# A change to a kernel

A Trainium2 kernel in Tile for eight cores. Each change is traced through the code before it is run; then its result is given, and at the end why.

## The inputs

From the reference program:

~~~python
D_MODEL = 1024
BATCH = 1
SEQ = 256
DEPTH = 1
HEAD_DIM = 64
H_SB = 6
H_MOBA = 5
H_DSA = 5
W_SB = H_SB * HEAD_DIM
W_MOBA = H_MOBA * HEAD_DIM
W_DSA = H_DSA * HEAD_DIM
MOBA_BLOCK = 256
MOBA_TOPK = 3
MOBA_Q_CHUNK = 64
DSA_TOPK_MAX = 256
IDX_HEADS = 8
IDX_DIM = 64
Q_BLOCK = 128
D_FF = -(-8 * D_MODEL // (3 * 256)) * 256
N_BRANCH = 3
D_IN = 3 * W_SB + 3 * W_MOBA + 3 * W_DSA + IDX_HEADS * IDX_DIM + IDX_DIM + IDX_HEADS + N_BRANCH * D_MODEL
RMS_EPS = 1e-6
NEG_BIG = -1e30
ALIBI_HEADS = H_MOBA + H_DSA
kernel_name = "hybrid_sb_moba_dsa_adaln_sandwich"
_drawn_inputs = setup_float32
def setup_float32(seed: int = 0) -> dict:
    key = jax.random.key(0)
    ks = jax.random.split(key, 16)
    nrm = lambda k, shape, s: jax.random.normal(k, shape, jnp.float32) * s
    L, D = DEPTH, D_MODEL
    return {
        "x": nrm(ks[0], (BATCH, SEQ, D), 1.0),
        "c": nrm(ks[1], (BATCH, D), 1.0),
        "w_ada": nrm(ks[2], (L, D, 6 * D), 0.5 * D ** -0.5),
        "b_ada": nrm(ks[3], (L, 6 * D), 0.01),
        "g_pre_mix": 1.0 + nrm(ks[4], (L, D), 0.02),
        "g_post_mix": 1.0 + nrm(ks[5], (L, D), 0.02),
        "w_in": nrm(ks[6], (L, D, D_IN), D ** -0.5),
        "b_gate": nrm(ks[7], (L, N_BRANCH * D), 0.01),
        "w_proj_sb": nrm(ks[8], (L, W_SB, D), W_SB ** -0.5),
        "w_proj_moba": nrm(ks[9], (L, W_MOBA, D), W_MOBA ** -0.5),
        "w_proj_dsa": nrm(ks[10], (L, W_DSA, D), W_DSA ** -0.5),
        "w_o": nrm(ks[11], (L, D, D), D ** -0.5),
        "g_pre_ffn": 1.0 + nrm(ks[12], (L, D), 0.02),
        "g_post_ffn": 1.0 + nrm(ks[13], (L, D), 0.02),
        "w_up": nrm(ks[14], (L, D, 2 * D_FF), D ** -0.5),
        "w_down": nrm(ks[15], (L, D_FF, D), D_FF ** -0.5),
    }
def setup_float32(seed=0):
    import zlib
    import numpy as np
    out = dict(_drawn_inputs(seed))
    spreads = {}
    factors = {'b_ada': 2.875,
     'g_pre_mix': 2.873,
     'g_post_mix': 8.0,
     'b_gate': 21.505,
     'g_pre_ffn': 22.579,
     'g_post_ffn': 33.176}
    for name, (base, spread) in spreads.items():
        noise = np.random.default_rng([zlib.crc32(name.encode()), seed]).standard_normal(out[name].shape)
        drawn = base * np.exp(spread * noise) if base else spread * noise
        out[name] = __import__('jax').numpy.asarray(drawn.astype(out[name].dtype))
    for name, factor in factors.items():
        out[name] = (out[name] * factor).astype(out[name].dtype)
    return out
def setup_inputs():
    return {k: jnp.asarray(v).astype(jnp.bfloat16) for k, v in setup_float32(0).items()}
~~~

## The kernel

This version passes the check below.

~~~python
import numpy as np
from concourse import mybir
import concourse.bass as bass
A = mybir.AluOpType
F = mybir.ActivationFunctionType
X = mybir.AxisListType.X
BF = mybir.dt.bfloat16
F32 = mybir.dt.float32
G8 = [list(range(8))]
ALL = ("core_a", "core_b", "hbm")
NEG = -1e30
def input_shard_spec():
    return {
        "c": (None, ALL),
        "w_ada": (None, ALL, None),
        "w_proj_sb": (None, None, ALL),
        "w_proj_moba": (None, None, ALL),
        "w_proj_dsa": (None, None, ALL),
        "w_o": (None, ALL, None),
        "w_down": (None, ALL, None),
    }
def _consts():
    import ml_dtypes
    bf = ml_dtypes.bfloat16
    q = np.arange(256)[:, None]
    k = np.arange(256)[None, :]
    strict = np.where(k < q, 0.0, 1.0)
    causal = np.where(k <= q, 0.0, 1.0)
    sl = (2.0 ** (-8.0 * np.arange(1, 11) / 10)).astype(np.float32)
    per = np.zeros(16, np.float32)
    per[6:11] = sl[0::2]
    per[11:16] = sl[1::2]
    al = np.zeros((32, 768), np.float32)
    r = per.copy()
    for i in range(3):
        p = r.astype(bf).astype(np.float32)
        al[i, 0:512] = np.repeat(p, 32)
        r = r - p
    al[0:3, 512:768] = np.arange(256, dtype=np.float32)[None]
    rep = NEG * np.tile(np.eye(32, dtype=np.float32), (1, 4))
    shared = np.concatenate([al, rep], 1)
    return np.concatenate([strict, causal, np.tile(shared, (8, 1))], 1).astype(np.float32).astype(bf)
def kernel(tc, ins, outs):
    with tc.manual_schedule():
        _body(tc, ins, outs)
def _body(tc, ins, outs):
    nc = tc.nc
    V, S, T, P = nc.vector, nc.scalar, nc.tensor, nc.gpsimd
    consts_d = nc.inline_tensor(_consts(), name="constsc")
    w_in = ins["w_in"][0]
    SYNC = mybir.DependencyInfo(mybir.DependencyClass.Sync, mybir.DependencyReason.DATA)
    def after(inst, on):
        tc.add_manual_dep(inst.ins, on.ins.name, SYNC, reason="pace")
    with tc.sbuf_pool(name="sb", bufs=1) as sb, tc.psum_pool(name="ps", bufs=1) as psp:
        n = [0]
        def t(shape, dt=F32, name=None):
            n[0] += 1
            return sb.tile(shape, dt, name=name or f"t{n[0]}")
        B = [psp.tile([128, 512], F32, name=f"bank{i}") for i in range(8)]
        x = t([128, 2, 1024], BF, "x")
        cc_ = t([128, 1], BF, "cc_")
        wa = t([128, 2048], BF, "wa")
        xo = t([128, 256], BF, "xo")
        wixk = t([128, 8, 72], BF, "wixk")
        wixq = t([128, 8, 512], BF, "wixq")
        prmA = t([56, 128], BF, "prmA")
        prmB = t([27, 128], BF, "prmB")
        cst = t([32, 1408], BF, "cst")
        mk = cst[:, 0:512].rearrange("p (a k) -> p a k", a=2)
        alib = cst[0:3, 512:1280]
        rep = cst[:, 1280:1408]
        msel = t([32, 256], BF, "msel")
        wqkv = t([128, 8, 384], BF, "wqkv")
        wg = t([128, 8, 3, 128], BF, "wg")
        wp = t([128, 8, 128], BF, "wp")
        wo = t([128, 1024], BF, "wo")
        wa2 = t([128, 4096], BF, "wa2")
        wup = t([128, 8, 2, 352], BF, "wup")
        wd = t([128, 3, 1024], BF, "wd")
        wz = t([128, 512], BF, "wz")
        idf = t([128, 128], F32, "idf")
        idb = t([128, 128], BF, "idb")
        onesf = t([128, 256], F32, "onesf")
        eps = t([128, 1], F32, "eps")
        G4 = t([128, 128], F32, "G4")
        repT = t([128, 32], F32, "repT")
        modp = t([128, 16], F32, "modp")
        modall = t([128, 8, 16], F32, "modall")
        modp2 = [t([128, 16], F32, f"modp2{i}") for i in range(2)]
        modall2 = [t([128, 8, 16], F32, f"modall2{i}") for i in range(2)]
        kixo = t([128, 32], F32, "kixo")
        kix = t([128, 8, 32], F32, "kix")
        ko = t([128, 256], BF, "ko")
        kall = t([128, 8, 256], BF, "kall")
        vo = t([128, 256], BF, "vo")
        vall = t([128, 8, 256], BF, "vall")
        qs = t([128, 8, 2, 32], BF, "qs")
        qall = t([128, 8, 64], BF, "qall")
        oT = [t([128, 4, 32], BF, f"oT{i}") for i in range(2)]
        oall = [t([128, 4, 8, 32], BF, f"oall{i}") for i in range(2)]
        yp = [t([128, 8, 32, 4], BF, f"yp{i}") for i in range(2)]
        yr = [t([128, 8, 128], BF, f"yr{i}") for i in range(2)]
        h2 = [t([128, 4, 32], BF, f"h2{i}") for i in range(2)]
        h2all = [t([128, 4, 8, 32], BF, f"h2all{i}") for i in range(2)]
        zp = [t([128, 8, 32, 4], BF, f"zp{i}") for i in range(2)]
        zr = [t([128, 8, 128], BF, f"zr{i}") for i in range(2)]
        fo = t([128, 256], BF, "fo")
        foall = t([128, 8, 256], BF, "foall")
        def load(out, in_, on=None):
            d = nc.sync.dma_start(out=out, in_=in_)
            if on is not None:
                after(d, on)
            return d
        xsrc = ins["x"][0].rearrange("(t p) d -> p t d", p=128)
        wqix = w_in[:, 3072:3584].rearrange("(k p) n -> p k n", p=128)
        load(x[:, 0, :], xsrc[:, 0, :])
        nc.scalar.dma_start(out=cc_[:], in_=ins["c"][0].rearrange("(p o) -> p o", o=1))
        load(x[:, 1, :], xsrc[:, 1, :])
        pid = nc.sync.partition_id()
        load(xo[:], ins["x"][0, bass.ds(pid * 32, 32), :].rearrange("r (a c) -> (r a) c", a=4))
        for i in range(2):
            nc.scalar.dma_start(out=wa[:, 1024 * i:1024 * i + 1024], in_=ins["w_ada"][0, :, 1024 * i:1024 * i + 1024])
        S.preload_act_table_set("natural_log_exp_and_others")
        load(prmA[0:48, :], ins["b_ada"][0].rearrange("(r p) -> r p", p=128))
        load(prmA[48:56, :], ins["g_pre_mix"][0].rearrange("(r p) -> r p", p=128))
        load(wixk[:], w_in[:, 3584:3656].rearrange("(k p) n -> p k n", p=128))
        load(wixq[:, 0:2, :], wqix[:, 0:2, :])
        V.memset(wz[:], 0.0)
        P.memset(eps[:], 1e-6)
        P.memset(idf[:], 1.0)
        P.affine_select(out=idf[:], in_=idf[:], pattern=[[1, 128]], compare_op=A.is_equal, fill=0.0, base=0, channel_multiplier=-1)
        P.tensor_copy(idb[:], idf[:])
        P.memset(G4[:], 1.0)
        g4 = G4[:].rearrange("p (g a) -> p g a", a=4)
        P.affine_select(out=g4, in_=g4, pattern=[[-4, 32], [0, 4]], compare_op=A.is_ge, fill=0.0, base=0, channel_multiplier=1)
        P.affine_select(out=g4, in_=g4, pattern=[[4, 32], [0, 4]], compare_op=A.is_ge, fill=0.0, base=3, channel_multiplier=-1)
        P.memset(onesf[:], 1.0)
        P.memset(qs[:], 0.0)
        def warm(k, b=7):
            for _ in range(k):
                T.matmul(B[b][:], wz[:, 0:128], wz[:], start=True, stop=True)
        with tc.collective(
            replica_groups=G8, sems=16,
            shared_outs=[modall[:], modall2[0][:], modall2[1][:], kix[:], kall[:], vall[:], qall[:], oall[0][:], oall[1][:], yr[0][:], yr[1][:], h2all[0][:], h2all[1][:], zr[0][:], zr[1][:], foall[:]],
        ) as cc:
            ns = [0]
            def send(*pairs, **kw):
                i = ns[0]
                ns[0] += 1
                inc = 0
                for dst, src, kw in pairs:
                    inc += cc.remote_dma_broadcast_einops(dst, src, remote_sem=cc.sems[i], **kw)
                cc.wait_inc(cc.sems[i], inc, acquire=[p[0] for p in pairs])
            AG2 = dict(repeat="R p f -> S p R f")
            AG3 = dict(repeat="R p c f -> S p c R f")
            A2A = dict(rearrange="R p S f -> S p R f")
            warm(9)
            e = t([128, 1])
            S.activation(e[:], cc_[:], F.Exp, scale=-1.0)
            ss = t([128, 2])
            ssb = t([128, 2])
            sq = t([128, 1024])
            sq2 = t([128, 1024])
            S.activation(sq[:], x[:, 0, :], F.Square, accum_out=ss[:, 0:1])
            S.activation(sq[:, 0:512], x[:, 1, 0:512], F.Square, accum_out=ssb[:, 0:1])
            V.tensor_scalar(out=e[:], in0=e[:], scalar1=1.0, scalar2=None, op0=A.add)
            V.reciprocal(e[:], e[:])
            ca = t([128, 1])
            V.tensor_tensor(out=ca[:], in0=e[:], in1=cc_[:], op=A.mult)
            chl = t([128, 2], BF)
            V.tensor_copy(chl[:, 0:1], ca[:])
            V.tensor_tensor(out=chl[:, 1:2], in0=ca[:], in1=chl[:, 0:1], op=A.subtract)
            V.scalar_tensor_tensor(out=sq2[:, 0:512], in0=x[:, 1, 512:1024], scalar=1.0, in1=x[:, 1, 512:1024], op0=A.mult, op1=A.mult, accum_out=ssb[:, 1:2])
            V.tensor_tensor(out=ss[:, 1:2], in0=ssb[:, 0:1], in1=ssb[:, 1:2], op=A.add)
            sso = t([128, 1])
            V.scalar_tensor_tensor(out=sq2[:, 512:768], in0=xo[:], scalar=1.0, in1=xo[:], op0=A.mult, op1=A.mult, accum_out=sso[:])
            rst = t([128, 2])
            S.activation(rst[:], ss[:], F.Ln, scale=1.0 / 1024, bias=eps[:])
            S.activation(rst[:], rst[:], F.Exp, scale=-0.5)
            D = t([128, 3, 2, 128], BF, "D")
            def diag_hi(i, r):
                S.activation(D[:, i, 0, :], idf[:], F.Copy, scale=r)
            def diag_lo(i, r):
                return V.scalar_tensor_tensor(out=D[:, i, 1, :], in0=idf[:], scalar=r, in1=D[:, i, 0, :], op0=A.mult, op1=A.subtract)
            diag_hi(1, rst[:, 1:2])
            pm = B[4]
            for j in range(16):
                T.matmul(pm[:, 2 * j:2 * j + 2], wa[:, 128 * j:128 * j + 128], chl[:], start=True, stop=True)
            T.matmul(B[5][:, 0:1], G4[:], sso[:], start=True, stop=True)
            warm(2)
            rso = t([128, 1])
            S.activation(rso[:], B[5][:, 0:1], F.Ln, scale=1.0 / 1024, bias=eps[:])
            S.activation(rso[:], rso[:], F.Exp, scale=-0.5)
            diag_hi(2, rso[:])
            modi = V.tensor_reduce(out=modp[:], in_=pm[:, 0:32].rearrange("p (j two) -> p j two", two=2), axis=X, op=A.add)
            V.tensor_scalar(out=D[:, 0, 0, :], in0=idb[:], scalar1=rst[:, 0:1], scalar2=None, op0=A.mult)
            send((modall[:], modp[:], AG2))
            lo0 = diag_lo(0, rst[:, 0:1])
            diag_lo(2, rso[:])
            diag_lo(1, rst[:, 1:2])
            V.tensor_reduce(out=repT[:], in_=idf[:].rearrange("p (m q) -> p q m", m=4), axis=X, op=A.add)
            load(wixq[:, 2:4, :], wqix[:, 2:4, :], lo0)
            load(wixq[:, 4:8, :], wqix[:, 4:8, :])
            load(prmB[24:27, :], ins["b_gate"][0].rearrange("(b r) -> b r", b=3)[:, bass.ds(pid * 128, 128)])
            for i, nm in enumerate(["g_post_mix", "g_pre_ffn", "g_post_ffn"]):
                load(prmB[8 * i:8 * i + 8, :], ins[nm][0].rearrange("(r p) -> r p", p=128))
            load(cst[:], consts_d[bass.ds(pid * 32, 32), :])
            def xt(tt, j0, j1):
                for j in range(j0, j1):
                    o = (j % 2) * 256 + tt * 128
                    for hl in range(2):
                        T.matmul(B[j // 2][:, o:o + 128], x[:, tt, 128 * j:128 * j + 128], D[:, tt, hl, :], start=(hl == 0), stop=(hl == 1))
            xt(0, 0, 8)
            prmT = t([128, 83], F32, "prmT")
            T.matmul(B[5][:, 128:184], prmA[:], idb[0:56, 0:56], start=True, stop=True)
            S.copy(prmT[:, 0:56], B[5][:, 128:184])
            for j in range(2):
                for hl in range(2):
                    T.matmul(B[6][:, 128 * j:128 * j + 128], xo[:, 128 * j:128 * j + 128], D[:, 2, hl, :], start=(hl == 0), stop=(hl == 1))
            xt(1, 0, 8)
            warm(3)
            m16 = t([128, 16], F32, "m16")
            V.tensor_reduce(out=m16[:], in_=modall[:].rearrange("p r f -> p f r"), axis=X, op=A.add)
            V.tensor_tensor(out=m16[:], in0=m16[:], in1=prmT[:, 0:16], op=A.add)
            a1 = t([128, 8], F32, "a1")
            V.scalar_tensor_tensor(out=a1[:], in0=m16[:, 8:16], scalar=1.0, in1=prmT[:, 48:56], op0=A.add, op1=A.mult)
            def ja(ap):
                return ap.rearrange("p (a j) -> p j a", j=2)
            ho = t([128, 8, 32], F32, "ho")
            V.tensor_tensor(out=ho[:].rearrange("p (j a) r -> p j r a", j=2), in0=B[6][:, 0:256].rearrange("p (j r a) -> p j r a", j=2, a=4), in1=ja(a1[:]).unsqueeze(2).broadcast_to([128, 2, 32, 4]), op=A.mult)
            V.tensor_tensor(out=ho[:].rearrange("p (j a) r -> p j a r", j=2), in0=ho[:].rearrange("p (j a) r -> p j a r", j=2), in1=ja(m16[:, 0:8]).unsqueeze(3).broadcast_to([128, 2, 4, 32]), op=A.add)
            hown = t([128, 8, 2, 32], BF, "hown")
            V.tensor_copy(hown[:, :, 0, :], ho[:])
            V.tensor_tensor(out=hown[:, :, 1, :], in0=ho[:], in1=hown[:, :, 0, :], op=A.subtract)
            hT = t([128, 8, 256], BF, "hT")
            def hchunk(j, eng):
                src = B[j // 2][:, (j % 2) * 256:(j % 2) * 256 + 256]
                if eng is S:
                    return S.activation(hT[:, j, :], src, F.Identity, scale=a1[:, j:j + 1], bias=m16[:, j:j + 1])
                return V.tensor_scalar(out=hT[:, j, :], in0=src, scalar1=a1[:, j:j + 1], scalar2=m16[:, j:j + 1], op0=A.mult, op1=A.add)
            for j in range(6):
                hch = hchunk(j, S)
            hchunk(6, V)
            korder = [2 * a + j for j in range(2) for a in range(4)]
            for i, k in enumerate(korder):
                for d in range(2):
                    T.matmul(B[4][64 * d:64 * d + 64, 0:64], wixk[:, k, 0:64], hown[:, i, :, :].rearrange("p a b -> p (a b)"), start=(i == 0), stop=(i == 7), tile_position=(0, 64 * d))
            kixi = V.tensor_reduce(out=kixo[:], in_=B[4][:, 0:64].rearrange("p (a b) -> p b a", a=2), axis=X, op=A.add)
            send((kix[:], kixo[:], AG2))
            hchunk(7, V)
            for i, k in enumerate(korder):
                for a in range(2):
                    T.matmul(B[5][0:32, 64:72], hown[:, i, a, :], wixk[:, k, 64:72], start=(i == 0 and a == 0), stop=(i == 7 and a == 1))
            w32 = t([32, 8], F32, "w32")
            S.copy(w32[:], B[5][0:32, 64:72])
            for m in range(4):
                for i, k in enumerate(korder):
                    T.matmul(B[6][:, 64 * m:64 + 64 * m], wixq[:, k, 128 * m:128 * m + 128], hown[:, i, :, :].rearrange("p a b -> p (a b)"), start=(i == 0), stop=(i == 7))
            qix = t([128, 4, 32], F32, "qix")
            V.tensor_reduce(out=qix[:], in_=B[6][:, 0:256].rearrange("p (m a b) -> p m b a", m=4, a=2), axis=X, op=A.add)
            for m in range(4):
                T.matmul(B[5][32 * m:32 * m + 32, 128:130], idf[0:32, 0:32], w32[:, 2 * m:2 * m + 2], start=True, stop=True, tile_position=(0, 32 * m))
            wv = t([128, 2], F32, "wv")
            S.copy(wv[:], B[5][:, 128:130])
            lw = t([128, 2, 32], F32, "lw")
            for par in range(2):
                V.tensor_scalar(out=lw[:, par, :], in0=repT[:], scalar1=wv[:, par:par + 1], scalar2=None, op0=A.mult)
            T.matmul(B[7][:, 0:27], prmB[:], idb[0:27, 0:27], start=True, stop=True)
            S.copy(prmT[:, 56:83], B[7][:, 0:27])
            for j in range(3):
                for i in range(2):
                    h = pid * 2 + i
                    ge6 = h >= 6
                    ge11 = h >= 11
                    base = h * 64 + ge6 * 768 + ge11 * 640
                    step = 384 - ge6 * 64
                    load(wqkv[:, :, j * 128 + i * 64: j * 128 + i * 64 + 64],
                         w_in[:, bass.ds(base + step * j, 64)].rearrange("(k p) n -> p k n", p=128), kixi if (i, j) == (0, 1) else None)
            wada2 = ins["w_ada"][0, :, 2048:6144]
            def load_wg(b, on=None):
                load(wg[:, :, b, :], w_in[:, bass.ds(pid * 128 + (3656 + 1024 * b), 128)].rearrange("(k p) n -> p k n", p=128), on)
            load_wg(0)
            load(wa2[:, 0:1024], wada2[:, 0:1024])
            kixf = kix[:].rearrange("p r f -> p (r f)")
            pl = [B[4][:, 0:256], B[5][:, 0:256]]
            for m in range(4):
                for par in range(2):
                    T.matmul(pl[par][32 * m:32 * m + 32, :], qix[64 * par:64 * par + 64, m, :], kixf[64 * par:64 * par + 64, :], start=True, stop=True, tile_position=(64 * par, 32 * m))
            warm(2)
            rl = t([128, 2, 256], F32, "rl")
            S.activation(rl[:, 0, :], pl[0], F.Relu)
            V.tensor_scalar(out=rl[:, 1, :], in0=pl[1], scalar1=0.0, scalar2=None, op0=A.max)
            for par in range(2):
                T.matmul(B[6][0:32, 0:256], lw[:, par, :], rl[:, par, :], start=(par == 0), stop=(par == 1))
            work = t([32, 256], F32, "work")
            V.scalar_tensor_tensor(out=work[:], in0=mk[:, 1, :], scalar=NEG, in1=B[6][0:32, 0:256], op0=A.mult, op1=A.add)
            m8 = t([32, 8], F32, "m8")
            def top_a():
                V.max(out=m8[:], in_=work[:])
            def top_b():
                return V.match_replace(out=work[:], in_to_replace=m8[:], in_values=work[:], imm_value=-3e38)
            for j in range(2):
                for k in range(8):
                    T.matmul(B[j][:, 0:256], wqkv[:, k, 128 * j:128 * j + 128], hT[:, k, :], start=(k == 0), stop=(k == 7))
            for tt in range(2):
                for k in range(8):
                    T.matmul(B[2][:, 128 * tt:128 * tt + 128], hT[:, k, 128 * tt:128 * tt + 128], wqkv[:, k, 256:384], start=(k == 0), stop=(k == 7))
            for i in range(2):
                S.activation(qs[64 * i:64 * i + 64, :, i, :], B[0][64 * i:64 * i + 64, 0:256].rearrange("p (s f) -> p s f", s=8), F.Copy, scale=0.125)
            S.copy(ko[:], B[1][:, 0:256])
            send((qall[:], qs[:].rearrange("p s i f -> p s (i f)"), A2A), (kall[:], ko[:], AG2))
            S.preload_act_table_set("softplus")
            vi = S.copy(vo[:], B[2][:, 0:256])
            send((vall[:], vo[:], AG2))
            for _ in range(6):
                top_a()
                top_b()
            kx = alib[:, 512:768]
            msk = [mk[:, 0, :], mk[:, 1, :], msel[:]]
            sc = [B[3][:, 0:256], B[4][:, 0:256], B[5][:, 0:256], B[6][:, 0:256]]
            def scores(t4):
                first = True
                if t4 > 0:
                    T.matmul(sc[t4], alib[:, 128 * t4:128 * t4 + 128], kx, start=True, stop=False)
                    first = False
                for j in range(4):
                    h = 4 * t4 + j
                    R, i = h // 2, h % 2
                    T.matmul(sc[t4][32 * j:32 * j + 32, :], qall[:, R, 32 * i:32 * i + 32], kall[:, R, :], start=first, stop=False, tile_position=(0, 32 * j))
            def masks(t4, parts):
                for j0, j1, m in parts:
                    T.matmul(sc[t4][32 * j0:32 * j1, :], rep[:, 32 * j0:32 * j1], msk[m], start=False, stop=True, tile_position=(0, 32 * j0))
            pt = [t([128, 256], BF, f"p{i}") for i in range(4)]
            PT = [t([128, 2, 128], BF, f"PT{i}") for i in range(4)]
            ptb = [B[0][:, 0:256], B[1][:, 0:256], B[0][:, 256:512], B[1][:, 256:512]]
            po = [B[2][:, 256:384], B[3][:, 256:384]]
            li = t([128, 4], F32, "li")
            nm = t([128, 4], F32, "nm")
            dg = t([128, 4, 128], BF, "dg")
            P.memset(li[0:64, 1:2], 1.0)
            def smax(t4, r0):
                V.tensor_reduce(out=nm[r0:128, t4:t4 + 1], in_=sc[t4][r0:128, :], axis=X, op=A.max, negate=True)
            def sexp(t4, r0):
                S.activation(pt[t4][r0:128, :], sc[t4][r0:128, :], F.Exp, bias=nm[r0:128, t4:t4 + 1], accum_out=li[r0:128, t4:t4 + 1])
            def sdiag(t4):
                V.reciprocal(li[:, t4:t4 + 1], li[:, t4:t4 + 1])
                V.tensor_scalar(out=dg[:, t4, :], in0=idb[:], scalar1=li[:, t4:t4 + 1], scalar2=None, op0=A.mult)
            def ptmm(t4):
                m = idb[:] if t4 == 0 else dg[:, t4, :]
                for kb in range(2):
                    T.matmul(ptb[t4][:, 128 * kb:128 * kb + 128], pt[t4][:, 128 * kb:128 * kb + 128], m, start=True, stop=True)
            def ptcopy(t4, eng):
                o = PT[t4][:].rearrange("p a b -> p (a b)")
                if eng is S:
                    S.copy(o, ptb[t4])
                else:
                    V.tensor_copy(o, ptb[t4])
            def pvmm(t4):
                for j in range(4):
                    h = 4 * t4 + j
                    R, i = h // 2, h % 2
                    for kb in range(2):
                        c0 = 128 * kb + 64 * i
                        T.matmul(po[t4 // 2][64 * i:64 * i + 64, 32 * (R % 4):32 * (R % 4) + 32], vall[:, R, c0:c0 + 64], PT[t4][:, kb, 32 * j:32 * j + 32], start=(kb == 0), stop=(kb == 1), tile_position=(0, 64 * i))
            hb = t([128, 3], F32, "hb")
            P.tensor_scalar(out=hb[:], in0=prmT[:, 80:83], scalar1=0.5, scalar2=None, op0=A.mult)
            gt = t([128, 3, 256], F32, "gt")
            pgs = [B[7][:, 0:256], B[1][:, 256:512], B[2][:, 0:256]]
            def gate(b):
                for k in range(8):
                    T.matmul(pgs[b], wg[:, k, b, :], hT[:, k, :], start=(k == 0), stop=(k == 7))
            def gtanh(b):
                S.activation(gt[:, b, :], pgs[b], F.Tanh, bias=hb[:, b:b + 1], scale=0.5)
            load_wg(1, vi)
            load_wg(2)
            load(wp[:, 0:3, :], ins["w_proj_sb"][0].rearrange("(k p) n -> p k n", p=128))
            load(wp[:, 3:5, :], ins["w_proj_moba"][0, 0:256].rearrange("(k p) n -> p k n", p=128))
            load(wp[0:64, 5, :], ins["w_proj_moba"][0, 256:320])
            load(wp[64:128, 5, :], ins["w_proj_dsa"][0, 0:64])
            load(wp[:, 6:8, :], ins["w_proj_dsa"][0, 64:320].rearrange("(k p) n -> p k n", p=128))
            load(wo[:], ins["w_o"][0])
            load(wa2[:, 1024:2048], wada2[:, 1024:2048])
            gate(0)
            scores(0)
            masks(0, [(0, 4, 0)])
            scores(1)
            masks(1, [(0, 2, 0), (2, 4, 1)])
            scores(2)
            scores(3)
            masks(2, [(0, 3, 1)])
            sp = [t([128, 256], F32, f"sp{i}") for i in range(2)]
            zc = [t([128, 256], F32, f"zc{i}") for i in range(2)]
            rc = [t([128, 256], F32, f"rc{i}") for i in range(2)]
            S.activation(sp[0][:], sc[0], F.Softplus)
            S.activation(sp[1][0:64, :], sc[1][0:64, :], F.Softplus)
            S.copy(zc[0][:], sc[0])
            S.copy(zc[1][0:64, :], sc[1][0:64, :])
            S.preload_act_table_set("exp_and_others")
            def scan(i, r1):
                V.tensor_tensor_scan(out=rc[i][0:r1, ::-1], data0=onesf[0:r1, :], data1=sp[i][0:r1, ::-1], initial=0.0, op0=A.mult, op1=A.add)
            def subz(i, r1):
                P.tensor_tensor(out=rc[i][0:r1, :], in0=zc[i][0:r1, :], in1=rc[i][0:r1, :], op=A.subtract)
            top_a()
            scan(0, 128)
            subz(0, 128)
            top_b()
            top_a()
            scan(1, 64)
            subz(1, 64)
            top_b()
            V.scalar_tensor_tensor(out=msel[:], in0=work[:], scalar=-2e38, in1=mk[:, 1, :], op0=A.is_gt, op1=A.max)
            smax(1, 64)
            gate(1)
            gtanh(0)
            S.activation(pt[0][:], rc[0][:], F.Exp)
            S.activation(pt[1][0:64, :], rc[1][0:64, :], F.Exp)
            ptmm(0)
            ptcopy(0, S)
            pvmm(0)
            gtanh(1)
            masks(2, [(3, 4, 2)])
            masks(3, [(0, 4, 2)])
            gate(2)
            sexp(1, 64)
            smax(2, 0)
            smax(3, 0)
            sexp(2, 0)
            sdiag(1)
            sexp(3, 0)
            sdiag(2)
            ptmm(1)
            ptcopy(1, S)
            ptmm(2)
            sdiag(3)
            ptcopy(2, S)
            pvmm(1)
            ptmm(3)
            pvmm(2)
            ptcopy(3, V)
            S.copy(oT[0][:].rearrange("p a b -> p (a b)"), po[0])
            send((oall[0][:], oT[0][:], AG3))
            pvmm(3)
            o2 = V.tensor_copy(oT[1][:].rearrange("p a b -> p (a b)"), po[1])
            send((oall[1][:], oT[1][:], AG3))
            gtanh(2)
            S.preload_act_table_set("natural_log_exp_and_others")
            def mod_part(bank, i):
                for j in range(16):
                    T.matmul(bank[:, 2 * j:2 * j + 2], wa2[:, 128 * (16 * i + j):128 * (16 * i + j) + 128], chl[:], start=True, stop=True)
                V.tensor_reduce(out=modp2[i][:], in_=bank[:, 0:32].rearrange("p (j two) -> p j two", two=2), axis=X, op=A.add)
                send((modall2[i][:], modp2[i][:], AG2))
            m32 = t([128, 32], F32, "m32")
            m32t = t([128, 4, 16], F32, "m32t")
            vec = t([128, 3, 8], F32, "vec")
            bc = t([128, 3, 2, 32, 4], F32, "bc")
            row = t([128, 3, 256], F32, "row")
            def mod_sum(i):
                a_ = modall2[i]
                m_ = m32[:, 16 * i:16 * i + 16]
                P.tensor_tensor(out=m32t[:], in0=a_[:, 0:4, :], in1=a_[:, 4:8, :], op=A.add)
                P.tensor_tensor(out=m32t[:, 0:2, :], in0=m32t[:, 0:2, :], in1=m32t[:, 2:4, :], op=A.add)
                P.tensor_tensor(out=m_, in0=m32t[:, 0, :], in1=m32t[:, 1, :], op=A.add)
                P.tensor_tensor(out=m_, in0=m_, in1=prmT[:, 16 + 16 * i:32 + 16 * i], op=A.add)
            def rowbc(v_):
                for j in range(2):
                    P.tensor_copy(bc[:, v_, j, :, :], ja(vec[:, v_, :])[:, j, :].unsqueeze(1).broadcast_to([128, 32, 4]))
            def rowvec(v_, bank, eng=S):
                for j in range(2):
                    T.matmul(bank[:, 128 * j:128 * j + 128], bc[:, v_, j, :, :].rearrange("p r a -> p (r a)"), idf[:], start=True, stop=True)
                if eng is S:
                    S.copy(row[:, v_, :], bank[:, 0:256])
                else:
                    V.tensor_copy(row[:, v_, :], bank[:, 0:256])
            mod_part(B[0], 0)
            mod_sum(0)
            P.tensor_tensor(out=vec[:, 0, :], in0=m32[:, 0:8], in1=prmT[:, 56:64], op=A.mult)
            rowbc(0)
            def load_up(g, kh, on=None):
                load(wup[:, 4 * kh:4 * kh + 4, g, :], ins["w_up"][0, 512 * kh:512 * kh + 512, bass.ds(pid * 352 + g * 2816, 352)].rearrange("(k p) n -> p k n", p=128), on)
            load(wa2[:, 2048:4096], wada2[:, 2048:4096], o2)
            load_up(0, 0)
            load_up(0, 1)
            groups = [
                [(0, 0, 128), (1, 0, 128), (2, 0, 128)],
                [(3, 0, 128), (4, 0, 128), (5, 0, 64)],
                [(5, 64, 128), (6, 0, 128), (7, 0, 128)],
            ]
            pb = [B[1][:, 0:256], B[5][:, 0:256], B[6][:, 0:256]]
            def proj(b, i):
                c, r0, r1 = groups[b][i]
                T.matmul(pb[b], wp[r0:r1, c, :], oall[c // 4][r0:r1, c % 4, :, :].rearrange("p r f -> p (r f)"), start=(i == 0), stop=(i == 2))
            mg = [t([128, 256], BF, f"mg{b}") for b in range(3)]
            mt = [t([128, 256], BF, f"mt{b}") for b in range(3)]
            for i in range(3):
                proj(0, i)
            V.scalar_tensor_tensor(out=mg[0][:], in0=gt[:, 0, :], scalar=1.0, in1=pb[0], op0=A.add, op1=A.mult)
            proj(1, 0)
            warm(1)
            proj(1, 1)
            proj(1, 2)
            for i in range(3):
                proj(2, i)
            V.scalar_tensor_tensor(out=mt[1][:], in0=gt[:, 1, :], scalar=1.0, in1=pb[1], op0=A.add, op1=A.mult)
            V.scalar_tensor_tensor(out=mt[2][:], in0=gt[:, 2, :], scalar=1.0, in1=pb[2], op0=A.add, op1=A.mult)
            V.tensor_tensor(out=mg[1][:], in0=mt[1][:], in1=mg[0][:], op=A.add)
            V.tensor_tensor(out=mg[2][:], in0=mt[2][:], in1=mg[1][:], op=A.add)
            def evac(src, dst, a, scale, eng):
                out = dst[:, :, :, a]
                in_ = src.rearrange("p (s r) -> p s r", s=8)
                if eng is S:
                    return S.activation(out, in_, F.Copy, scale=scale)
                return V.tensor_scalar(out=out, in0=in_, scalar1=scale, scalar2=None, op0=A.mult)
            warm(3)
            yb = [0, 2, 3, 4, 1, 5, 6, 7]
            for j in range(2):
                for a in range(4):
                    c = 2 * a + j
                    py = B[yb[4 * j + a]][:, 0:256]
                    T.matmul(py, wo[:, 128 * c:128 * c + 128], mg[2][:], start=True, stop=True)
                    ye = evac(py, yp[j], a, 0.5, S if a % 2 == 0 else V)
                send((yr[j][:], yp[j][:].rearrange("p s r a -> p s (r a)"), A2A))
            load_up(1, 0, ye)
            load_up(1, 1)
            rowvec(0, B[0])
            mod_part(B[2], 1)
            mod_sum(1)
            P.tensor_scalar(out=vec[:, 1, :], in0=m32[:, 16:24], scalar1=1.0, scalar2=None, op0=A.add)
            P.tensor_tensor(out=vec[:, 1, :], in0=vec[:, 1, :], in1=prmT[:, 64:72], op=A.mult)
            rowbc(1)
            P.tensor_tensor(out=vec[:, 2, :], in0=m32[:, 24:32], in1=prmT[:, 72:80], op=A.mult)
            rowbc(2)
            warm(3)
            scr = t([128, 256], F32, "scr")
            scr2 = t([128, 256], F32, "scr2")
            def rstd(cols, dst):
                for i, ap in enumerate(cols):
                    T.matmul(dst, G4[:], ap, start=(i == 0), stop=(i == len(cols) - 1))
                r = t([128, 1])
                S.activation(r[:], dst, F.Ln, scale=1.0 / 1024, bias=eps[:])
                S.activation(r[:], r[:], F.Exp, scale=-0.5)
                return r
            def normed_add(src, ys, gg, base, out, slot):
                q2 = t([128, 2])
                u = t([128, 256])
                for j in range(2):
                    y = ys[j][:, 0:128]
                    for R in range(8):
                        T.matmul(y, src[j][:, R, :], idb[:], start=(R == 0), stop=(R == 7))
                    S.activation(scr[:, 128 * j:128 * j + 128], y, F.Square, accum_out=q2[:, j:j + 1])
                    V.tensor_tensor(out=u[:, 128 * j:128 * j + 128], in0=y, in1=gg[:, 128 * j:128 * j + 128], op=A.mult)
                r = rstd([q2[:, 0:1], q2[:, 1:2]], slot)
                return V.scalar_tensor_tensor(out=out, in0=u[:], scalar=r[:], in1=base, op0=A.mult, op1=A.add)
            x1 = t([128, 256], F32, "x1")
            normed_add(yr, [B[3], B[4]], row[:, 0, :], xo[:], x1[:], B[1][:, 0:1])
            q2 = t([128, 2])
            S.activation(scr[:, 0:128], x1[:, 0:128], F.Square, accum_out=q2[:, 0:1])
            V.scalar_tensor_tensor(out=scr2[:, 0:128], in0=x1[:, 128:256], scalar=1.0, in1=x1[:, 128:256], op0=A.mult, op1=A.mult, accum_out=q2[:, 1:2])
            rowvec(1, B[0], V)
            r2 = rstd([q2[:, 0:1], q2[:, 1:2]], B[5][:, 4:5])
            warm(3)
            h2t = t([128, 256], BF, "h2t")
            for j in range(2):
                V.scalar_tensor_tensor(out=h2t[:, 128 * j:128 * j + 128], in0=x1[:, 128 * j:128 * j + 128], scalar=r2[:], in1=row[:, 1, 128 * j:128 * j + 128], op0=A.mult, op1=A.mult)
            S.preload_act_table_set("silu_and_others")
            for j in range(2):
                hp = B[5 + j][:, 256:384]
                T.matmul(hp, h2t[:, 128 * j:128 * j + 128], idb[:], start=True, stop=True)
                h2i = V.tensor_tensor(out=h2[j][:], in0=hp.rearrange("p (r a) -> p a r", a=4), in1=ja(m32[:, 8:16])[:, j, :].unsqueeze(2).broadcast_to([128, 4, 32]), op=A.add)
                send((h2all[j][:], h2[j][:], dict(repeat="R p a f -> S p a R f")))
            load(wd[:, 0:2, :], ins["w_down"][0, 0:256].rearrange("(k p) n -> p k n", p=128), h2i)
            load(wd[0:96, 2, :], ins["w_down"][0, 256:352])
            warm(4)
            at = t([128, 3, 256], BF, "at")
            th = t([128, 3, 256], F32, "th")
            ub = [[B[0][:, 0:256], B[1][:, 0:256]], [B[5][:, 0:256], B[6][:, 0:256]], [B[2][:, 0:256], B[3][:, 0:256]]]
            def up(j, m, g):
                M = 128 if m < 2 else 96
                for a in range(4):
                    T.matmul(ub[m][g][0:M, :], wup[:, 2 * a + j, g, 128 * m:128 * m + M], h2all[j][:, a, :, :].rearrange("p r f -> p (r f)"), start=(j == 0 and a == 0), stop=(j == 1 and a == 3))
            for m in range(3):
                for g in range(2):
                    up(0, m, g)
            for m in range(3):
                M = 128 if m < 2 else 96
                for g in range(2):
                    up(1, m, g)
                S.activation(th[0:M, m, :], ub[m][0][0:M, :], F.Silu)
                V.tensor_tensor(out=at[0:M, m, :], in0=ub[m][1][0:M, :], in1=th[0:M, m, :], op=A.mult)
            zs = [4, 7, 0, 1, 5, 6, 2, 3]
            def down(i, ms):
                c = 2 * (i % 4) + i // 4
                for m in ms:
                    M = 128 if m < 2 else 96
                    T.matmul(B[zs[i]][:, 0:256], wd[0:M, m, 128 * c:128 * c + 128], at[0:M, m, :], start=(m == 0), stop=(m == 2))
            for i in range(4):
                down(i, (0, 1))
            for i in range(8):
                down(i, (2,) if i < 4 else (0, 1, 2))
                evac(B[zs[i]][:, 0:256], zp[i // 4], i % 4, 1.0, S if i % 2 == 0 else V)
                if i % 4 == 3:
                    send((zr[i // 4][:], zp[i // 4][:].rearrange("p s r a -> p s (r a)"), A2A))
            S.preload_act_table_set("natural_log_exp_and_others")
            rowvec(2, B[4])
            warm(3, 7)
            normed_add(zr, [B[0], B[1]], row[:, 2, :], x1[:], fo[:], B[5][:, 8:9])
            for i in range(2):
                send((foall[64 * i:64 * i + 64], fo[64 * i:64 * i + 64, :], AG2))
        osrc = outs[0][0].rearrange("(R r) (a c) -> (r a) R c", r=32, a=4)
        nc.sync.dma_start(out=osrc[0:64], in_=foall[0:64])
        nc.scalar.dma_start(out=osrc[64:128], in_=foall[64:128])
~~~

## The check

Each version is built for the chip and then run in the instruction-level simulator with its race detector on. The run must end, and the outputs must be finite and agree with the reference within bounds. A version can fail by a data race, a semaphore race, a deadlock, NaN or inf, wrong values, a read of memory that it has not written, or a refusal by the build. The simulator fills memory that was never written with NaN and refuses most reads of bytes that still belong to an earlier tile. Tile gives a tile its slot at its first write; tiles of one tag take their slots in the order in which the code first writes them, while other ready work may be reordered; a deadlock over slots is found when the kernel is built.

## Change 1, to the kernel above

~~~diff
--- before.py
+++ after.py
@@ -114,13 +114,13 @@
         xsrc = ins["x"][0].rearrange("(t p) d -> p t d", p=128)
         wqix = w_in[:, 3072:3584].rearrange("(k p) n -> p k n", p=128)
         load(x[:, 0, :], xsrc[:, 0, :])
-        nc.scalar.dma_start(out=cc_[:], in_=ins["c"][0].rearrange("(p o) -> p o", o=1))
+        S.preload_act_table_set("natural_log_exp_and_others")
+        P.dma_start(out=cc_[:], in_=ins["c"][0].rearrange("(p o) -> p o", o=1))
         load(x[:, 1, :], xsrc[:, 1, :])
+        P.dma_start(out=wa[:, 0:1024], in_=ins["w_ada"][0, :, 0:1024])
         pid = nc.sync.partition_id()
         load(xo[:], ins["x"][0, bass.ds(pid * 32, 32), :].rearrange("r (a c) -> (r a) c", a=4))
-        for i in range(2):
-            nc.scalar.dma_start(out=wa[:, 1024 * i:1024 * i + 1024], in_=ins["w_ada"][0, :, 1024 * i:1024 * i + 1024])
-        S.preload_act_table_set("natural_log_exp_and_others")
+        load(wa[:, 1024:2048], ins["w_ada"][0, :, 1024:2048])
         load(prmA[0:48, :], ins["b_ada"][0].rearrange("(r p) -> r p", p=128))
         load(prmA[48:56, :], ins["g_pre_mix"][0].rearrange("(r p) -> r p", p=128))
         load(wixk[:], w_in[:, 3584:3656].rearrange("(k p) n -> p k n", p=128))
@@ -175,30 +175,30 @@
             sso = t([128, 1])
             V.scalar_tensor_tensor(out=sq2[:, 512:768], in0=xo[:], scalar=1.0, in1=xo[:], op0=A.mult, op1=A.mult, accum_out=sso[:])
             rst = t([128, 2])
+            rso = t([128, 1])
+            D = t([128, 3, 2, 128], BF, "D")
+            prmT = t([128, 83], F32, "prmT")
             S.activation(rst[:], ss[:], F.Ln, scale=1.0 / 1024, bias=eps[:])
             S.activation(rst[:], rst[:], F.Exp, scale=-0.5)
-            D = t([128, 3, 2, 128], BF, "D")
+            pm = B[4]
+            for j in range(8):
+                T.matmul(pm[:, 2 * j:2 * j + 2], wa[:, 128 * j:128 * j + 128], chl[:], start=True, stop=True)
+            T.matmul(B[5][:, 0:1], G4[:], sso[:], start=True, stop=True)
+            for j in range(8, 16):
+                T.matmul(pm[:, 2 * j:2 * j + 2], wa[:, 128 * j:128 * j + 128], chl[:], start=True, stop=True)
+            S.activation(rso[:], B[5][:, 0:1], F.Ln, scale=1.0 / 1024, bias=eps[:])
+            S.activation(D[:, 1, 0, :], idf[:], F.Copy, scale=rst[:, 1:2])
+            S.activation(rso[:], rso[:], F.Exp, scale=-0.5)
             def diag_hi(i, r):
-                S.activation(D[:, i, 0, :], idf[:], F.Copy, scale=r)
+                V.tensor_scalar(out=D[:, i, 0, :], in0=idb[:], scalar1=r, scalar2=None, op0=A.mult)
             def diag_lo(i, r):
                 return V.scalar_tensor_tensor(out=D[:, i, 1, :], in0=idf[:], scalar=r, in1=D[:, i, 0, :], op0=A.mult, op1=A.subtract)
-            diag_hi(1, rst[:, 1:2])
-            pm = B[4]
-            for j in range(16):
-                T.matmul(pm[:, 2 * j:2 * j + 2], wa[:, 128 * j:128 * j + 128], chl[:], start=True, stop=True)
-            T.matmul(B[5][:, 0:1], G4[:], sso[:], start=True, stop=True)
-            warm(2)
-            rso = t([128, 1])
-            S.activation(rso[:], B[5][:, 0:1], F.Ln, scale=1.0 / 1024, bias=eps[:])
-            S.activation(rso[:], rso[:], F.Exp, scale=-0.5)
-            diag_hi(2, rso[:])
+            diag_hi(0, rst[:, 0:1])
             modi = V.tensor_reduce(out=modp[:], in_=pm[:, 0:32].rearrange("p (j two) -> p j two", two=2), axis=X, op=A.add)
-            V.tensor_scalar(out=D[:, 0, 0, :], in0=idb[:], scalar1=rst[:, 0:1], scalar2=None, op0=A.mult)
             send((modall[:], modp[:], AG2))
             lo0 = diag_lo(0, rst[:, 0:1])
+            diag_hi(2, rso[:])
             diag_lo(2, rso[:])
-            diag_lo(1, rst[:, 1:2])
-            V.tensor_reduce(out=repT[:], in_=idf[:].rearrange("p (m q) -> p q m", m=4), axis=X, op=A.add)
             load(wixq[:, 2:4, :], wqix[:, 2:4, :], lo0)
             load(wixq[:, 4:8, :], wqix[:, 4:8, :])
             load(prmB[24:27, :], ins["b_gate"][0].rearrange("(b r) -> b r", b=3)[:, bass.ds(pid * 128, 128)])
@@ -210,19 +210,20 @@
                     o = (j % 2) * 256 + tt * 128
                     for hl in range(2):
                         T.matmul(B[j // 2][:, o:o + 128], x[:, tt, 128 * j:128 * j + 128], D[:, tt, hl, :], start=(hl == 0), stop=(hl == 1))
+            T.matmul(B[7][:, 0:56], prmA[:], idb[0:56, 0:56], start=True, stop=True)
+            S.copy(prmT[:, 0:56], B[7][:, 0:56])
+            warm(1, 6)
             xt(0, 0, 8)
-            prmT = t([128, 83], F32, "prmT")
-            T.matmul(B[5][:, 128:184], prmA[:], idb[0:56, 0:56], start=True, stop=True)
-            S.copy(prmT[:, 0:56], B[5][:, 128:184])
             for j in range(2):
                 for hl in range(2):
                     T.matmul(B[6][:, 128 * j:128 * j + 128], xo[:, 128 * j:128 * j + 128], D[:, 2, hl, :], start=(hl == 0), stop=(hl == 1))
+            m16 = t([128, 16], F32, "m16")
+            V.tensor_reduce(out=m16[:], in_=modall[:].rearrange("p r f -> p f r"), axis=X, op=A.add)
+            diag_lo(1, rst[:, 1:2])
+            V.tensor_tensor(out=m16[:], in0=m16[:], in1=prmT[:, 0:16], op=A.add)
+            a1 = t([128, 8], F32, "a1")
             xt(1, 0, 8)
             warm(3)
-            m16 = t([128, 16], F32, "m16")
-            V.tensor_reduce(out=m16[:], in_=modall[:].rearrange("p r f -> p f r"), axis=X, op=A.add)
-            V.tensor_tensor(out=m16[:], in0=m16[:], in1=prmT[:, 0:16], op=A.add)
-            a1 = t([128, 8], F32, "a1")
             V.scalar_tensor_tensor(out=a1[:], in0=m16[:, 8:16], scalar=1.0, in1=prmT[:, 48:56], op0=A.add, op1=A.mult)
             def ja(ap):
                 return ap.rearrange("p (a j) -> p j a", j=2)
@@ -267,6 +268,7 @@
                 V.tensor_scalar(out=lw[:, par, :], in0=repT[:], scalar1=wv[:, par:par + 1], scalar2=None, op0=A.mult)
             T.matmul(B[7][:, 0:27], prmB[:], idb[0:27, 0:27], start=True, stop=True)
             S.copy(prmT[:, 56:83], B[7][:, 0:27])
+            V.tensor_reduce(out=repT[:], in_=idf[:].rearrange("p (m q) -> p q m", m=4), axis=X, op=A.add)
             for j in range(3):
                 for i in range(2):
                     h = pid * 2 + i
@@ -333,28 +335,26 @@
             pt = [t([128, 256], BF, f"p{i}") for i in range(4)]
             PT = [t([128, 2, 128], BF, f"PT{i}") for i in range(4)]
             ptb = [B[0][:, 0:256], B[1][:, 0:256], B[0][:, 256:512], B[1][:, 256:512]]
-            po = [B[2][:, 256:384], B[3][:, 256:384]]
-            li = t([128, 4], F32, "li")
+            po = [B[2][:, 256:384], B[4][:, 256:384]]
+            lb = [B[2][:, 384:512], B[4][:, 384:512]]
+            onesb = t([128, 64], BF, "onesb")
+            P.memset(onesb[:], 1.0)
             nm = t([128, 4], F32, "nm")
-            dg = t([128, 4, 128], BF, "dg")
-            P.memset(li[0:64, 1:2], 1.0)
             def smax(t4, r0):
                 V.tensor_reduce(out=nm[r0:128, t4:t4 + 1], in_=sc[t4][r0:128, :], axis=X, op=A.max, negate=True)
             def sexp(t4, r0):
-                S.activation(pt[t4][r0:128, :], sc[t4][r0:128, :], F.Exp, bias=nm[r0:128, t4:t4 + 1], accum_out=li[r0:128, t4:t4 + 1])
-            def sdiag(t4):
-                V.reciprocal(li[:, t4:t4 + 1], li[:, t4:t4 + 1])
-                V.tensor_scalar(out=dg[:, t4, :], in0=idb[:], scalar1=li[:, t4:t4 + 1], scalar2=None, op0=A.mult)
+                S.activation(pt[t4][r0:128, :], sc[t4][r0:128, :], F.Exp, bias=nm[r0:128, t4:t4 + 1])
             def ptmm(t4):
-                m = idb[:] if t4 == 0 else dg[:, t4, :]
                 for kb in range(2):
-                    T.matmul(ptb[t4][:, 128 * kb:128 * kb + 128], pt[t4][:, 128 * kb:128 * kb + 128], m, start=True, stop=True)
-            def ptcopy(t4, eng):
-                o = PT[t4][:].rearrange("p a b -> p (a b)")
+                    T.matmul(ptb[t4][:, 128 * kb:128 * kb + 128], pt[t4][:, 128 * kb:128 * kb + 128], idb[:], start=True, stop=True)
+            def ptcopy(t4, eng, kb=None):
+                o, i_ = PT[t4][:].rearrange("p a b -> p (a b)"), ptb[t4]
+                if kb is not None:
+                    o, i_ = PT[t4][:, kb, :], i_[:, 128 * kb:128 * kb + 128]
                 if eng is S:
-                    S.copy(o, ptb[t4])
+                    S.copy(o, i_)
                 else:
-                    V.tensor_copy(o, ptb[t4])
+                    V.tensor_copy(o, i_)
             def pvmm(t4):
                 for j in range(4):
                     h = 4 * t4 + j
@@ -362,10 +362,18 @@
                     for kb in range(2):
                         c0 = 128 * kb + 64 * i
                         T.matmul(po[t4 // 2][64 * i:64 * i + 64, 32 * (R % 4):32 * (R % 4) + 32], vall[:, R, c0:c0 + 64], PT[t4][:, kb, 32 * j:32 * j + 32], start=(kb == 0), stop=(kb == 1), tile_position=(0, 64 * i))
+            rl_ = [t([128, 128], F32, f"rl{i}") for i in range(2)]
+            def lmm(t4):
+                for j in range(4):
+                    h = 4 * t4 + j
+                    R, i = h // 2, h % 2
+                    if h >= 6:
+                        for kb in range(2):
+                            T.matmul(lb[t4 // 2][64 * i:64 * i + 64, 32 * (R % 4):32 * (R % 4) + 32], onesb[:], PT[t4][:, kb, 32 * j:32 * j + 32], start=(kb == 0), stop=(kb == 1), tile_position=(0, 64 * i))
             hb = t([128, 3], F32, "hb")
             P.tensor_scalar(out=hb[:], in0=prmT[:, 80:83], scalar1=0.5, scalar2=None, op0=A.mult)
             gt = t([128, 3, 256], F32, "gt")
-            pgs = [B[7][:, 0:256], B[1][:, 256:512], B[2][:, 0:256]]
+            pgs = [B[7][:, 0:256], B[3][:, 256:512], B[3][:, 0:256]]
             def gate(b):
                 for k in range(8):
                     T.matmul(pgs[b], wg[:, k, b, :], hT[:, k, :], start=(k == 0), stop=(k == 7))
@@ -396,53 +404,53 @@
             S.copy(zc[0][:], sc[0])
             S.copy(zc[1][0:64, :], sc[1][0:64, :])
             S.preload_act_table_set("exp_and_others")
-            def scan(i, r1):
+            def sbsum(i, r1):
                 V.tensor_tensor_scan(out=rc[i][0:r1, ::-1], data0=onesf[0:r1, :], data1=sp[i][0:r1, ::-1], initial=0.0, op0=A.mult, op1=A.add)
-            def subz(i, r1):
                 P.tensor_tensor(out=rc[i][0:r1, :], in0=zc[i][0:r1, :], in1=rc[i][0:r1, :], op=A.subtract)
             top_a()
-            scan(0, 128)
-            subz(0, 128)
+            sbsum(0, 128)
             top_b()
             top_a()
-            scan(1, 64)
-            subz(1, 64)
+            sbsum(1, 64)
             top_b()
             V.scalar_tensor_tensor(out=msel[:], in0=work[:], scalar=-2e38, in1=mk[:, 1, :], op0=A.is_gt, op1=A.max)
             smax(1, 64)
             gate(1)
-            gtanh(0)
             S.activation(pt[0][:], rc[0][:], F.Exp)
-            S.activation(pt[1][0:64, :], rc[1][0:64, :], F.Exp)
             ptmm(0)
             ptcopy(0, S)
-            pvmm(0)
-            gtanh(1)
+            S.activation(pt[1][0:64, :], rc[1][0:64, :], F.Exp)
             masks(2, [(3, 4, 2)])
             masks(3, [(0, 4, 2)])
             gate(2)
-            sexp(1, 64)
             smax(2, 0)
             smax(3, 0)
+            sexp(1, 64)
+            ptmm(1)
             sexp(2, 0)
-            sdiag(1)
             sexp(3, 0)
-            sdiag(2)
-            ptmm(1)
-            ptcopy(1, S)
+            ptcopy(1, V)
             ptmm(2)
-            sdiag(3)
+            lmm(1)
+            pvmm(0)
+            pvmm(1)
             ptcopy(2, S)
-            pvmm(1)
             ptmm(3)
+            ptcopy(3, V, 0)
+            ptcopy(3, S, 1)
+            lmm(2)
             pvmm(2)
-            ptcopy(3, V)
-            S.copy(oT[0][:].rearrange("p a b -> p (a b)"), po[0])
+            lmm(3)
+            V.reciprocal(rl_[0][:, 96:128], lb[0][:, 96:128])
+            V.tensor_copy(oT[0][:, 0:3, :].rearrange("p a b -> p (a b)"), po[0][:, 0:96])
+            V.tensor_tensor(out=oT[0][:, 3, :], in0=po[0][:, 96:128], in1=rl_[0][:, 96:128], op=A.mult)
             send((oall[0][:], oT[0][:], AG3))
             pvmm(3)
-            o2 = V.tensor_copy(oT[1][:].rearrange("p a b -> p (a b)"), po[1])
+            V.reciprocal(rl_[1][:], lb[1])
+            o2 = V.tensor_tensor(out=oT[1][:].rearrange("p a b -> p (a b)"), in0=po[1], in1=rl_[1][:], op=A.mult)
             send((oall[1][:], oT[1][:], AG3))
-            gtanh(2)
+            for b in range(3):
+                gtanh(b)
             S.preload_act_table_set("natural_log_exp_and_others")
             def mod_part(bank, i):
                 for j in range(16):
~~~

### Trace

1. The diff in its order, without judgement.
- Load hunk: `cc_` and `wa[:, 0:1024]` move to `P.dma_start`, `wa[:, 1024:2048]` moves to the sync queue, and the table preload moves up.
- Norm hunk: `rso`, `D`, `prmT` are allocated earlier. The 16 `pm` matmuls in B[4] are split 8 + 8 around the B[5] column. `D[:, 1, 0, :]` is written on S, and `diag_hi` becomes a V op. Two lines go: `diag_lo(1, ...)` and the `V.tensor_reduce(out=repT[:], ...)`.
- xt hunk: the `prmA` transpose moves from B[5] to `B[7][:, 0:56]`, `warm(1, 6)` is added, `m16` moves up, and `diag_lo(1, ...)` reappears before `xt(1, 0, 8)`.
- lw hunk: the `repT` reduce reappears after `S.copy(prmT[:, 56:83], B[7][:, 0:27])`.
- Attention helpers: `li` and `dg` go. `onesb`, `lb` and `rl_` come. `po[1]` moves to `B[4][:, 256:384]`, `pgs[1]` and `pgs[2]` to B[3].
- Attention body: `scan` and `subz` merge, `sdiag` goes, `lmm` and the divisions after PV come, and the three `gtanh` calls move to the end.

2. Loads. Does any use precede its load? `e` reads `cc_` on S after the P DMA in program order, and the first `pm` matmul reads `wa[:, 0:128]` much later. Halves 0:1024 and 1024:2048 cover all of `wa`. A plain copy is legal from GpSimd, where the Trainium skill's DMA page places SWDGE. Tile derives the waits from the recorded accesses. Closed by the two `wa` lines.

3. `D`. Slot (0, hi) is written by `diag_hi(0, ...)` and (0, lo) by `diag_lo(0, ...)`, both before `xt(0, 0, 8)`. Slot (2, hi) and (2, lo) are written before the `xo` matmuls. Slot (1, hi) is the S activation, and (1, lo) the moved `diag_lo(1, ...)`, which stands just above `xt(1, 0, 8)`. `rso` is written by Ln and Exp before both slot-2 readers. All six parts have a writer ahead of their reader.

4. B[4] and B[5] in the norm part. `pm` columns 0:32 are sixteen separate start/stop groups with nothing accumulating across them, so splitting at j = 8 changes no value. `modp` reads after j = 15. The B[5] column has its own bank.

5. `prmT[:, 0:56]`. It is written by `S.copy(prmT[:, 0:56], B[7][:, 0:56])` before the `m16` add. B[7] is free of live data there, as only `warm` used it. `warm(1, 6)` fills B[6] before the `xo` matmuls, whose start flags overwrite columns 0:256. Closed.

6. `repT`. The removed line was its only writer before; is there still a writer ahead of every reader? The reader is:
`V.tensor_scalar(out=lw[:, par, :], in0=repT[:], scalar1=wv[:, par:par + 1], ...)`, for par = 0 and 1.
In the changed text the order at that place is: `wv` copy, `lw` allocated, the two `lw` ops, the `prmB` matmul into B[7], the copy to `prmT[:, 56:83]`, and only then
`V.tensor_reduce(out=repT[:], in_=idf[:]..., axis=X, op=A.add)`.
The par = 0 trip reads all 128 × 32 fp32 of `repT`. No line above writes any byte of it: `repT = t([128, 32], F32, "repT")` only names the tile, and no P memset or load touches it.

7. Could scheduling bring the reduce ahead of the reads? The body runs inside `tc.manual_schedule()`, and both instructions are on V, with the reader first in program order. Dependency tracking would take the pair as a write after a read and hold the reduce behind the `lw` ops. Nothing allows it to pass them. Tile also gives `repT` its slot at the first write, which now follows the read, so at the read the tile has no written content at all.

8. Does the bad value matter if it is merely read? `lw` feeds `T.matmul(B[6][0:32, 0:256], lw[:, par, :], rl[:, par, :], ...)`, then `work`, `m8` and `msel`, and thus the DSA mask. With NaN-filled memory the index scores become NaN. The read itself comes earlier than any of these.

9. `li` and `dg` removal. Does any reader remain? `sexp` lost its `accum_out`, `ptmm` uses `idb` for all four, and `sdiag` is gone at all call sites. No reader remains. `pt[1][0:64, :]` comes from the Exp of `rc[1]` and `[64:128]` from `sexp(1, 64)`, both ahead of `ptmm(1)`.

10. `lmm`. For t4 = 1, h = 6 and 7 give R = 3, i = 0 and 1, columns 96:128 on partitions 0:64 and 64:128 of `lb[0]`. That is exactly the part `rl_[0][:, 96:128]` reads. For t4 = 2, h = 8..11 gives R = 4, 5, columns 0:64 of `lb[1]`; t4 = 3 gives R = 6, 7, columns 64:128. All of `lb[1]` is written before `V.reciprocal(rl_[1][:], lb[1])`. `oT[0][:, 0:3, :]` holds h = 0..5, the stick-breaking heads, which need no division.

11. Bits in shared banks. Could a start flag in B[2] or B[4] clear an open group? Each kb = 0, kb = 1 pair is issued back to back with nothing between, and `lmm` and `pvmm` never interleave inside a pair. `sc[1]` in B[4] is fully accumulated before `po[1]` starts there. The divisions take two PSUM inputs in no op: `rl_` is in SBUF.

12. Gates in B[3]. `gate(1)` writes columns 256:512 and `gate(2)` columns 0:256, after `sp[0]` and `zc[0]` have read `sc[0]`. Each is an unbroken eight-matmul group, and B[3] is not reused before the late `gtanh` calls. B[7] with gate 0 sees no `warm` in between, the next being `proj`'s after `gtanh`. Closed.

13. Weighing. The attention rewrite holds up in the banks and columns traced. The one fault is the `repT` reduce moved below its two readers, certain on every schedule, with no other writer. It is met as a read of never-written memory at the `lw` op; NaN further on would be the consequence, and a build refusal over the unplaced tile is the lesser alternative. The forecast is a failure by a read of unwritten memory.

Verdict before the run: it reads memory that it has not written, or goes out of bounds (chance of passing: 3 in 100).

### Result

The version read memory that it had not written, or went out of bounds.

~~~text
concourse.bass_interp.WorkerFailure: Worker process crashed during simulation: 1 (exit code 1), 2 (exit code 1), 3 (exit code 1), 4 (exit code 1), 5 (exit code 1), 6 (exit code 1), 7 (exit code 1), 8 (exit code 1)
Worker 1 raised RuntimeError: Attempt to read data for sbuf tensor repT_133 (id: 29) accessed memory that's uninitialized
(The other workers' errors are in this exception's `raised`, and on stderr.)
~~~

## Trying a fix

Step 6 found this fault: the message of Worker 1 names `repT_133`, the tile that both `lw` ops read ahead of its only writer. The other workers' errors are left out. The repair must put the reduce before the `lw` loop, still later than the original place.

~~~diff
--- before.py
+++ after.py
@@ -265,9 +265,9 @@
             S.copy(wv[:], B[5][:, 128:130])
             lw = t([128, 2, 32], F32, "lw")
+            V.tensor_reduce(out=repT[:], in_=idf[:].rearrange("p (m q) -> p q m", m=4), axis=X, op=A.add)
             for par in range(2):
                 V.tensor_scalar(out=lw[:, par, :], in0=repT[:], scalar1=wv[:, par:par + 1], scalar2=None, op0=A.mult)
             T.matmul(B[7][:, 0:27], prmB[:], idb[0:27, 0:27], start=True, stop=True)
             S.copy(prmT[:, 56:83], B[7][:, 0:27])
-            V.tensor_reduce(out=repT[:], in_=idf[:].rearrange("p (m q) -> p q m", m=4), axis=X, op=A.add)
             for j in range(3):
                 for i in range(2):
~~~

The reduce fills all 128 × 32 values of `repT` from `idf` before either `lw` op reads them, and Tile orders the pair. No tile, bank or semaphore is added. The remaining risk lies in code the first run had not reached: the sums in `lb`, the late division and the gates sharing B[3]. Their writers precede their readers and their groups stay closed, so a pass is likely. Chance of passing: 90 in 100.

The patched version passed the check.

The run confirms that the reduce, placed ahead of the `lw` loop, cures the fault, and that the late division and the gates in B[3] pass; the patched version was not run on a chip. It adds no more order than the data needs, and the reduce stays later than in the kernel. "still later than the original place" is no requirement: the old line after `diag_lo` would cure it too, but gives up that move.

## Why change 1 failed

The rule comes from the check: a read of memory never written, such as the `lw` ops make here, is refused. In the kernel before the change, the reduce stood far above the `lw` ops in program order, so Tile ordered them after it.

A chip would be harmed too (not run): `lw` would scale whatever bytes lay in SBUF, and its product goes through `work` to `msel`, so the DSA heads could pick wrong keys. That follows from the code.

The trace in hindsight. Step 6 decided it: it listed the order at the `lw` ops and found no earlier writer. Step 7 kept the reduce behind the reads.

Step 1 is false in "Two lines go": `warm(2)` leaves that hunk as well and does not come back there. Its "the three `gtanh` calls move to the end" is false too: `gtanh(2)` already stood after the second `oall` send, and only `gtanh(0)` and `gtanh(1)` move there. Neither slip has a bearing on the fault.

The head, column and bank counts of steps 10 to 12 recount correctly: h = 6 and 7 fill columns 96:128 of `lb[0]`, and h = 8 to 15 fill all of `lb[1]`.

The first result settles step 13's lesser alternative: the build went through and the simulator refused the read. The NaN path of step 8 was not run. The attention rewrite, which the patched version keeps, passed the check.

To carry over. When a change moves the first writer of any bytes of a buffer later in program order, on whichever engine, list every reader of those bytes and check that each still stands below a writer of them.
